# A change to a kernel

A Trainium2 kernel in Tile for eight cores. Each change is traced through the code before it is run; then its result is given, and at the end why.

## The reference

~~~python
import jax, jax.numpy as jnp
from jax import lax
import numpy as np
D_MODEL = 1024
BATCH = 1
SEQ = 512
DEPTH = 2
CHUNK = 64
SC_WIDTH = D_MODEL // 2
SC_KERNEL = 3
GLA_HEADS = 4
GLA_DK = D_MODEL // 2 // GLA_HEADS
GLA_DV = D_MODEL // GLA_HEADS
GLA_RANK = 16
GLA_GATE_NORM = 16.0
CF_KERNEL = 31
MLP_HIDDEN = 4 * D_MODEL
EPS = 1e-6
GLA_KEY = GLA_HEADS * GLA_DK
GLA_VAL = GLA_HEADS * GLA_DV
AB_SPLIT = (SC_WIDTH, SC_WIDTH, SC_WIDTH, GLA_KEY, GLA_KEY, GLA_VAL, GLA_VAL, GLA_RANK)
AB_IN = sum(AB_SPLIT)
AB_MIX = SC_WIDTH + GLA_VAL
kernel_name = "hybrid_shortconv_gla_conformer_trunk"
def rms_norm(x, g):
    xf = x.astype(jnp.float32)
    y = xf * lax.rsqrt(jnp.mean(jnp.square(xf), axis=-1, keepdims=True) + EPS)
    return (y * g.astype(jnp.float32)).astype(x.dtype)
def layer_norm(x, g, b):
    xf = x.astype(jnp.float32)
    mu = jnp.mean(xf, axis=-1, keepdims=True)
    xc = xf - mu
    y = xc * lax.rsqrt(jnp.mean(jnp.square(xc), axis=-1, keepdims=True) + EPS)
    return (y * g.astype(jnp.float32) + b.astype(jnp.float32)).astype(x.dtype)
def causal_depthwise_conv(x, w):
    K, C = w.shape
    return lax.conv_general_dilated(
        x, w[:, None, :].astype(x.dtype), window_strides=(1,), padding=[(K - 1, 0)],
        dimension_numbers=('NWC', 'WIO', 'NWC'), feature_group_count=C)
def split_cols(z, sizes):
    idx, acc = [], 0
    for s in sizes[:-1]:
        acc += s
        idx.append(acc)
    return jnp.split(z, idx, axis=-1)
def gla_chunked(q, k, v, gk, g_out, norm_g):
    B, T, _ = q.shape
    N = T // CHUNK
    out_dtype = v.dtype
    def heads(t, d):
        return t.reshape(B, N, CHUNK, GLA_HEADS, d).transpose(1, 0, 3, 2, 4).astype(jnp.float32)
    qh = heads(q, GLA_DK) * (GLA_DK ** -0.5)
    kh = heads(k, GLA_DK)
    vh = heads(v, GLA_DV)
    gh = heads(jax.nn.log_sigmoid(gk.astype(jnp.float32)) / GLA_GATE_NORM, GLA_DK)
    causal = jnp.tril(jnp.ones((CHUNK, CHUNK), dtype=bool))[None, None, :, :, None]
    def body(S, inp):
        qc, kc, vc, gc = inp
        b = jnp.cumsum(gc, axis=2)
        b_last = b[:, :, -1, :]
        o_inter = jnp.einsum('bhik,bhkv->bhiv', qc * jnp.exp(b), S)
        diff = b[:, :, :, None, :] - b[:, :, None, :, :]
        decay = jnp.where(causal, jnp.exp(jnp.minimum(diff, 0.0)), 0.0)
        attn = jnp.einsum('bhik,bhijk,bhjk->bhij', qc, decay, kc)
        o = o_inter + jnp.einsum('bhij,bhjv->bhiv', attn, vc)
        S_new = S * jnp.exp(b_last)[..., None] + jnp.einsum(
            'bhjk,bhjv->bhkv', kc * jnp.exp(b_last[:, :, None, :] - b), vc)
        return S_new, o
    S0 = jnp.zeros((B, GLA_HEADS, GLA_DK, GLA_DV), jnp.float32)
    _, o = lax.scan(body, S0, (qh, kh, vh, gh))
    o = o.transpose(1, 0, 3, 2, 4).reshape(B, T, GLA_HEADS, GLA_DV)
    o = rms_norm(o, norm_g) * jax.nn.silu(g_out.astype(jnp.float32).reshape(B, T, GLA_HEADS, GLA_DV))
    return o.reshape(B, T, GLA_VAL).astype(out_dtype)
def shortconv_gla_mixer(h, w_in, w_gk2, b_gk2, w_sc, gla_norm_g, w_out):
    z = h @ w_in
    sc_x, sc_b, sc_c, q, k, v, g_out, gk_lr = split_cols(z, AB_SPLIT)
    y_a = sc_b * causal_depthwise_conv(sc_c * sc_x, w_sc)
    gk = gk_lr @ w_gk2 + b_gk2
    y_b = gla_chunked(q, k, v, gk, g_out, gla_norm_g)
    return jnp.concatenate([y_a, y_b], axis=-1) @ w_out
def conformer_conv(h, w_pw1, b_pw1, w_dw, b_dw, ln_g, ln_b, w_pw2, b_pw2):
    u = h @ w_pw1 + b_pw1
    u1, u2 = jnp.split(u, 2, axis=-1)
    u = u1 * jax.nn.sigmoid(u2)
    d = causal_depthwise_conv(u, w_dw) + b_dw
    d = jax.nn.silu(layer_norm(d, ln_g, ln_b))
    return d @ w_pw2 + b_pw2
def setup_float32(seed: int = 0) -> dict:
    key = jax.random.key(0)
    ks = iter(jax.random.split(key, 32))
    ne = (DEPTH + 1) // 2
    no = DEPTH // 2
    D = D_MODEL
    def nrm(shape, scale):
        return jax.random.normal(next(ks), shape, jnp.float32) * scale
    def gain(shape):
        return 1.0 + nrm(shape, 0.02)
    return {
        "x": nrm((BATCH, SEQ, D), 1.0),
        "norm_mix_pre": gain((DEPTH, D)),
        "norm_mix_post": gain((DEPTH, D)),
        "norm_mlp_pre": gain((DEPTH, D)),
        "norm_mlp_post": gain((DEPTH, D)),
        "ab_w_in": nrm((ne, D, AB_IN), D ** -0.5),
        "gla_w_gk2": nrm((ne, GLA_RANK, GLA_KEY), GLA_RANK ** -0.5),
        "gla_b_gk2": nrm((ne, GLA_KEY), 0.01),
        "sc_w_conv": nrm((ne, SC_KERNEL, SC_WIDTH), SC_KERNEL ** -0.5),
        "gla_norm_g": gain((ne, GLA_DV)),
        "ab_w_out": nrm((ne, AB_MIX, D), AB_MIX ** -0.5),
        "cf_w_pw1": nrm((no, D, 2 * D), D ** -0.5),
        "cf_b_pw1": nrm((no, 2 * D), 0.01),
        "cf_w_dw": nrm((no, CF_KERNEL, D), CF_KERNEL ** -0.5),
        "cf_b_dw": nrm((no, D), 0.01),
        "cf_ln_g": gain((no, D)),
        "cf_ln_b": nrm((no, D), 0.01),
        "cf_w_pw2": nrm((no, D, D), D ** -0.5),
        "cf_b_pw2": nrm((no, D), 0.01),
        "mlp_w1": nrm((DEPTH, D, MLP_HIDDEN), D ** -0.5),
        "mlp_w2": nrm((DEPTH, MLP_HIDDEN, D), MLP_HIDDEN ** -0.5),
    }
def reference_float32(x, norm_mix_pre, norm_mix_post, norm_mlp_pre, norm_mlp_post,
              ab_w_in, gla_w_gk2, gla_b_gk2, sc_w_conv, gla_norm_g, ab_w_out,
              cf_w_pw1, cf_b_pw1, cf_w_dw, cf_b_dw, cf_ln_g, cf_ln_b, cf_w_pw2, cf_b_pw2,
              mlp_w1, mlp_w2):
    for layer in range(DEPTH):
        i = layer // 2
        h = rms_norm(x, norm_mix_pre[layer])
        if layer % 2 == 0:
            y = shortconv_gla_mixer(h, ab_w_in[i], gla_w_gk2[i], gla_b_gk2[i],
                                    sc_w_conv[i], gla_norm_g[i], ab_w_out[i])
        else:
            y = conformer_conv(h, cf_w_pw1[i], cf_b_pw1[i], cf_w_dw[i], cf_b_dw[i],
                               cf_ln_g[i], cf_ln_b[i], cf_w_pw2[i], cf_b_pw2[i])
        x = x + rms_norm(y, norm_mix_post[layer])
        h = rms_norm(x, norm_mlp_pre[layer])
        y = jnp.square(jax.nn.relu(h @ mlp_w1[layer])) @ mlp_w2[layer]
        x = x + rms_norm(y, norm_mlp_post[layer])
    return x
_drawn_inputs = setup_float32
def setup_float32(seed=0):
    import zlib
    import numpy as np
    out = dict(_drawn_inputs(seed))
    spreads = {}
    factors = {'norm_mix_post': 2.914,
     'norm_mlp_pre': 3.347,
     'norm_mlp_post': 10.866,
     'gla_b_gk2': 8.0,
     'gla_norm_g': 5.177,
     'cf_b_pw1': 8.0,
     'cf_b_dw': 5.486,
     'cf_ln_g': 24.762,
     'cf_ln_b': 49.831,
     'cf_b_pw2': 35.471}
    for name, (base, spread) in spreads.items():
        noise = np.random.default_rng([zlib.crc32(name.encode()), seed]).standard_normal(out[name].shape)
        drawn = base * np.exp(spread * noise) if base else spread * noise
        out[name] = __import__('jax').numpy.asarray(drawn.astype(out[name].dtype))
    for name, factor in factors.items():
        out[name] = (out[name] * factor).astype(out[name].dtype)
    return out
def setup_inputs():
    return {k: jnp.asarray(v).astype(jnp.bfloat16) for k, v in setup_float32(0).items()}
def reference(**inputs):
    out = reference_float32(**{k: v.astype(jnp.float32) for k, v in inputs.items()})
    return jax.tree.map(lambda v: v.astype(jnp.bfloat16), out)
~~~

## The kernel

This version passes the check below.

~~~python
import numpy as np
import concourse.tile as tile
import concourse.bass as bass
from concourse import mybir
BF = mybir.dt.bfloat16
F32 = mybir.dt.float32
A = mybir.ActivationFunctionType
Op = mybir.AluOpType
ALL = [list(range(8))]
EPS = 1e-6
def input_shard_spec():
    m = ("core_a", "core_b", "hbm")
    return {
        "mlp_w1": (None, None, m),
        "mlp_w2": (None, m, None),
        "cf_w_dw": (None, None, m),
        "cf_b_dw": (None, m),
    }
def kernel(tc, ins, outs):
    nc = tc.nc
    class Pinned:
        def __init__(self, eng):
            self.eng = eng
        def __getattr__(self, nm):
            f = getattr(self.eng, nm)
            def call(*a, **k):
                return tc.keep_in_program_order(f(*a, **k))
            return call
    V, S, P, T = Pinned(nc.vector), Pinned(nc.scalar), Pinned(nc.gpsimd), Pinned(nc.tensor)
    out = outs[0]
    pid = nc.sync.partition_id()
    half = pid // 4
    j = pid % 4
    ahalf = nc.scalar.partition_id() // 4
    vpid = nc.vector.partition_id()
    vj = vpid % 4
    flags_np = np.zeros((8, 128, 2), np.float32)
    flags_np[4:, :, 0] = 1.0
    flags_d = nc.inline_tensor(flags_np)
    ident_d = nc.inline_tensor(np.eye(128, dtype=np.float32))
    tri_np = np.zeros((128, 64), np.float32)
    for p in range(128):
        tri_np[p, (p % 64):] = 1.0
    tri_d = nc.inline_tensor(tri_np)
    import contextlib
    with contextlib.ExitStack() as st:
        sb = st.enter_context(tc.sbuf_pool(name="sb", bufs=1))
        pm = st.enter_context(tc.psum_pool(name="pm", bufs=4))
        px = st.enter_context(tc.psum_pool(name="px", bufs=2))
        py = st.enter_context(tc.psum_pool(name="py", bufs=1))
        alias = {"hf0_1": "hf0_0", "hf0_2": "hf0_0", "hf1_1": "hf1_0", "hf1_2": "hf1_0", "oall0": "w_p2", "oall1": "w1_0", "xc": "of", "sig": "sg", "hn": "u", "xt": "rsrc0", "junk2": "rsrc1", "onesf": "rdst0"}
        def tl(name, shape, dt=BF):
            return sb.tile(shape, dt, name=alias.get(name, name))
        def mm_bank(name="mm"):
            return pm.tile([128, 512], F32, name="mm")
        S.preload_act_table_set("natural_log_exp_and_others")
        L = nc.sync
        G = nc.gpsimd
        xt = tl("xt", [128, 2, 1024])
        L.dma_start(out=xt[:, 0], in_=ins["x"][0, bass.ds(half * 256, 128), :])
        S.dma_start(out=xt[:, 1], in_=ins["x"][0, bass.ds(ahalf * 256 + 128, 128), :])
        identf = tl("identf", [128, 128], F32)
        G.dma_start(out=identf[:], in_=ident_d[:])
        vrA = tl("vrA", [16, 128])
        G.memset(vrA[:], 0.0)
        G.dma_start(out=vrA[0:8, :], in_=ins["norm_mix_pre"][0:1, :].rearrange("l (c p) -> (l c) p", p=128))
        xh = tl("xh", [2, 1024])
        L.dma_start(out=xh[:], in_=ins["x"][0, 254:256, :])
        w_in = ins["ab_w_in"][0]
        def wcols(name, off, n, mul):
            t = tl(name, [128, 8, n])
            L.dma_start(out=t[:], in_=w_in[:, bass.ds(j * mul + off, n)].rearrange("(k p) c -> p k c", p=128))
            return t
        w_lr = tl("w_lr", [128, 8, 16])
        L.dma_start(out=w_lr[:], in_=w_in[:, 4608:4624].rearrange("(k p) c -> p k c", p=128))
        wgk2 = tl("wgk2", [16, 128])
        L.dma_start(out=wgk2[:], in_=ins["gla_w_gk2"][0, :, bass.ds(j * 128, 128)])
        L.dma_start(out=vrA[8:9, :], in_=ins["gla_b_gk2"][0:1, bass.ds(j * 128, 128)])
        w_k = wcols("w_k", 2048, 128, 128)
        w_v = wcols("w_v", 2560, 256, 256)
        w_q = wcols("w_q", 1536, 128, 128)
        vr = tl("vr", [128, 128])
        flags = tl("flags", [128, 2], F32)
        L.dma_start(out=flags[:], in_=flags_d[bass.ds(pid, 1)].rearrange("a p f -> (a p) f"))
        L.dma_start(out=vr[91:94, :], in_=ins["sc_w_conv"][0, :, bass.ds(j * 128, 128)])
        L.dma_start(out=vr[94:95, :], in_=ins["cf_b_pw1"][0:1, bass.ds(pid * 128, 128)])
        L.dma_start(out=vr[95:96, :], in_=ins["cf_b_pw1"][0:1, bass.ds(pid * 128 + 1024, 128)])
        w_g = wcols("w_g", 3584, 256, 256)
        w_sx = wcols("w_sx", 0, 128, 128)
        w_sc = wcols("w_sc", 1024, 128, 128)
        w_sb = wcols("w_sb", 512, 128, 128)
        tri = tl("tri", [128, 64], F32)
        G.dma_start(out=tri[:], in_=tri_d[:])
        for nm, r0 in (("norm_mix_pre", 0), ("norm_mix_post", 16), ("norm_mlp_pre", 32), ("norm_mlp_post", 48)):
            G.dma_start(out=vr[r0:r0 + 16, :], in_=ins[nm][:, :].rearrange("l (c p) -> (l c) p", p=128))
        for nm, r0, r in (("cf_ln_g", 64, 8), ("cf_ln_b", 72, 8), ("cf_b_pw2", 80, 8), ("gla_norm_g", 88, 2), ("gla_b_gk2", 90, 1)):
            src = ins[nm][:, 0:128 * r]
            G.dma_start(out=vr[r0:r0 + r, :], in_=src.rearrange("l (c p) -> (l c) p", p=128))
        G.dma_start(out=vr[96:97, :], in_=ins["cf_b_dw"][:, :])
        G.dma_start(out=vr[97:128, :], in_=ins["cf_w_dw"][0])
        bp2 = tl("bp2", [1, 1024])
        G.dma_start(out=bp2[:], in_=ins["cf_b_pw2"][:, :])
        w_o = tl("w_o", [128, 3, 1024])
        L.dma_start(out=w_o[:, 0], in_=ins["ab_w_out"][0, bass.ds(j * 128, 128), :])
        L.dma_start(out=w_o[:, 1:3], in_=ins["ab_w_out"][0, bass.ds(j * 256 + 512, 256), :].rearrange("(k p) c -> p k c", p=128))
        xr = tl("xr", [64, 1024])
        for h in range(2):
            L.dma_start(out=xr[h * 32:h * 32 + 32], in_=ins["x"][0, bass.ds(pid * 32 + h * 256, 32), :])
        def gate(t, src):
            if src is not None:
                P.tensor_copy(t, src)
        w1 = [tl(f"w1_{l}", [128, 8, 512]) for l in range(2)]
        w2 = [tl(f"w2_{l}", [128, 4, 1024]) for l in range(2)]
        w_p1 = tl("w_p1", [128, 2, 8, 128])
        w_p2 = tl("w_p2", [128, 8, 1024])
        def load_w1(l, src=None):
            for k in range(0, 8, 4):
                gate(w1[l][0:1, k, 0:1], src)
                L.dma_start(out=w1[l][:, k:k + 4], in_=ins["mlp_w1"][l, k * 128:(k + 4) * 128].rearrange("(k p) c -> p k c", p=128))
        def load_w2(l, src=None):
            for k in range(0, 4, 2):
                gate(w2[l][0:1, k, 0:1], src)
                L.dma_start(out=w2[l][:, k:k + 2], in_=ins["mlp_w2"][l, k * 128:(k + 2) * 128].rearrange("(k p) c -> p k c", p=128))
        def load_p1(src):
            for h in range(2):
                gate(w_p1[0:1, h, 0, 0:1], src)
                L.dma_start(out=w_p1[:, h], in_=ins["cf_w_pw1"][0, :, bass.ds(pid * 128 + h * 1024, 128)].rearrange("(k p) c -> p k c", p=128))
        def load_p2(src):
            for k in range(0, 8, 2):
                gate(w_p2[0:1, k, 0:1], src)
                L.dma_start(out=w_p2[:, k:k + 2], in_=ins["cf_w_pw2"][0, k * 128:(k + 2) * 128].rearrange("(k p) c -> p k c", p=128))
        ident = tl("ident", [128, 128])
        onesd = tl("onesd", [128, 128])
        V.memset(onesd[:], 1.0 / 1024)
        ones256 = tl("ones256", [128, 128])
        V.memset(ones256[:], 1.0 / 256)
        ones1 = tl("ones1", [1, 64])
        V.memset(ones1[:], 1.0)
        eps = tl("eps", [128, 1], F32)
        V.memset(eps[:], EPS)
        wz = tl("wz", [128, 512])
        V.memset(wz[:], 0.0)
        onesf = tl("onesf", [128, 256], F32)
        V.memset(onesf[:], 1.0)
        Gt = tl("Gt", [128, 257], F32)
        V.memset(Gt[:, 0:1], 0.0)
        c40 = tl("c40", [128, 1], F32)
        V.memset(c40[:], 40.0)
        vsel = tl("vsel", [128, 4], F32)
        V.memset(vsel[:], 0.0)
        vdum = tl("vdum", [128, 1], F32)
        V.tensor_copy(vdum[:], vsel[:, bass.ds(vj, 1)])
        ssq = tl("ssq", [128, 3], F32)
        KK = tl("KK", [128, 4, 4, 64])
        V.memset(KK[:], 0.0)
        def warm(n, rhs=None):
            d = mm_bank()
            for _ in range(n):
                T.matmul(d[:], lhsT=onesd[:], rhs=wz[:] if rhs is None else rhs, start=True, stop=True)
        warm(9)
        at = tl("at", [128, 2, 128])
        V.memset(at[:], 0.0)
        up = tl("up", [128, 30 + 512])
        V.memset(up[:, 0:30], 0.0)
        V.tensor_copy(ident[:], identf[:])
        vec = tl("vec", [128, 128], F32)
        vecb = tl("vecb", [128, 32])
        def bc(col, n=8, w=64):
            return vec[:, col:col + n].unsqueeze(2).broadcast_to([128, n, w])
        def bca(w):
            return veca[:, 0:8].unsqueeze(2).broadcast_to([128, 8, w])
        junk = tl("junk", [128, 1024])
        junk2 = tl("junk2", [128, 1024])
        rs = tl("rs", [128, 3], F32)
        hn = tl("hn", [128, 2, 1024])
        hh = tl("hh", [2, 1024])
        hT = tl("hT", [128, 8, 258])
        S.activation(junk[:], xt[:, 0], A.Square, accum_out=ssq[:, 0:1])
        V.scalar_tensor_tensor(out=junk2[:], in0=xt[:, 1], scalar=1.0, in1=xt[:, 1], op0=Op.mult, op1=Op.mult, accum_out=ssq[:, 1:2])
        S.activation(rs[:, 0:2], ssq[:, 0:2], A.Ln, scale=1.0 / 1024, bias=eps[:])
        S.activation(rs[:, 0:2], rs[:, 0:2], A.Exp, scale=-0.5)
        S.activation(junk[0:2], xh[:], A.Square, accum_out=ssq[0:2, 2:3])
        S.activation(rs[0:2, 2:3], ssq[0:2, 2:3], A.Ln, scale=1.0 / 1024, bias=eps[0:2])
        S.activation(rs[0:2, 2:3], rs[0:2, 2:3], A.Exp, scale=-0.5)
        vpa = px.tile([128, 16], BF, name="sm")
        T.transpose(vpa[:], vrA[:], ident[0:16, 0:16])
        veca = tl("veca", [128, 16], F32)
        V.tensor_copy(veca[:], vpa[:])
        for q in range(2):
            V.tensor_scalar(out=hn[:, q], in0=xt[:, q], scalar1=rs[:, q:q + 1], scalar2=None, op0=Op.mult)
        for q in range(2):
            tp = px.tile([128, 8, 128], BF, name="sm")
            for k in range(8):
                T.transpose(tp[:, k], hn[:, q, k * 128:(k + 1) * 128], ident[:])
            warm(2)
            V.tensor_tensor(out=hT[:, 0:5, 2 + q * 128:2 + (q + 1) * 128], in0=tp[:, 0:5], in1=veca[:, 0:5].unsqueeze(2).broadcast_to([128, 5, 128]), op=Op.mult)
            for k in range(5, 8):
                S.activation(hT[:, k, 2 + q * 128:2 + (q + 1) * 128], tp[:, k], A.Copy, scale=veca[:, k:k + 1])
        hr = hT[:, :, 2:258]
        def proj(o, w, c0=0, n=128, rhs=None):
            for k in range(8):
                T.matmul(o, lhsT=w[:, k, c0:c0 + n], rhs=(hr if rhs is None else rhs)[:, k], start=(k == 0), stop=(k == 7), skip_group_check=True)
            return o
        V.tensor_scalar(out=hh[:], in0=xh[:], scalar1=rs[0:2, 2:3], scalar2=flags[0:2, 0:1], op0=Op.mult, op1=Op.mult)
        lr_ps = proj(mm_bank()[0:16, 0:256], w_lr, 0, 16)
        lrT = tl("lrT", [16, 256])
        V.tensor_copy(lrT[:], lr_ps)
        gk_ps = mm_bank()[:, 0:256]
        T.matmul(gk_ps, lhsT=wgk2[:], rhs=lrT[:], start=True, stop=True)
        t1 = tl("t1", [128, 256], F32)
        xg = tl("xg", [128, 256], F32)
        S.activation(t1[:], gk_ps, A.Abs, bias=veca[:, 8:9])
        V.tensor_scalar(out=xg[:], in0=gk_ps, scalar1=veca[:, 8:9], scalar2=-160.0, op0=Op.add, op1=Op.max)
        S.activation(t1[:], t1[:], A.Exp, scale=-1.0)
        S.activation(t1[:], t1[:], A.Ln, bias=1.0)
        k_ps = proj(mm_bank()[:, 0:256], w_k)
        v_ps = mm_bank()[:].rearrange("p (b c) -> p b c", b=2)
        for tb in range(2):
            for k in range(8):
                T.matmul(v_ps[:, tb], lhsT=hr[:, k, tb * 128:(tb + 1) * 128], rhs=w_v[:, k], start=(k == 0), stop=(k == 7), skip_group_check=True)
        tph = px.tile([128, 8, 2], BF, name="sm")
        for k in range(8):
            T.transpose(tph[:, k], hh[:, k * 128:(k + 1) * 128], ident[0:2, 0:2])
        q_ps = proj(mm_bank()[:, 0:256], w_q)
        V.scalar_tensor_tensor(out=xg[:], in0=xg[:], scalar=0.0, in1=t1[:], op0=Op.min, op1=Op.subtract)
        V.tensor_tensor_scan(out=Gt[:, 1:257], data0=onesf[:], data1=xg[:], initial=0.0, op0=Op.mult, op1=Op.add)
        Gm = Gt[:, 1:257].rearrange("p (m i) -> p m i", i=16)
        ref = Gm[:, :, 7]
        refc = ref.rearrange("p (c s) -> p c s", c=4)
        gs = Gt[:, 0:256].rearrange("p (c i) -> p c i", i=64)[:, :, 0]
        ge = Gt[:, 1:257].rearrange("p (c i) -> p c i", i=64)[:, :, 63]
        D = tl("D", [128, 256], F32)
        sm = tl("sm_", [128, 132], F32)
        V.tensor_tensor(out=D[:].rearrange("p (m i) -> p m i", i=16), in0=Gm, in1=ref.unsqueeze(2).broadcast_to([128, 16, 16]), op=Op.subtract)
        Ek = tl("Ek", [128, 256], F32)
        S.activation(Ek[:], D[:], A.Exp, scale=-1.0 / 16)
        def c44(x):
            return x.unsqueeze(2).broadcast_to([128, 4, 4])
        def s4(o):
            return sm[:, o:o + 16].rearrange("p (c s) -> p c s", c=4)
        V.tensor_tensor(out=s4(32), in0=Gt[:, 256:257].unsqueeze(2).broadcast_to([128, 4, 4]), in1=refc, op=Op.subtract)
        V.tensor_tensor(out=s4(0), in0=refc, in1=c44(gs), op=Op.subtract)
        V.tensor_tensor(out=s4(16), in0=c44(ge), in1=refc, op=Op.subtract)
        V.tensor_copy(sm[:, 48:64], ref)
        V.tensor_tensor(out=sm[:, 128:132], in0=ge, in1=gs, op=Op.subtract)
        V.tensor_tensor(out=sm[:, 64:128].rearrange("p (c s r) -> p c s r", c=4, s=4), in0=refc.unsqueeze(3).broadcast_to([128, 4, 4, 4]), in1=refc.unsqueeze(2).broadcast_to([128, 4, 4, 4]), op=Op.subtract)
        V.tensor_scalar(out=sm[:, 64:128], in0=sm[:, 64:128], scalar1=0.0, scalar2=None, op0=Op.min)
        S.activation(sm[:], sm[:], A.Exp, scale=1.0 / 16)
        vsb = tl("vsb", [128, 2, 256])
        S.copy(vsb[:], v_ps)
        Eq = tl("Eq", [128, 256], F32)
        S.activation(Eq[:], D[:], A.Exp, scale=1.0 / 16)
        er, el, elE, erX, ec = sm[:, 0:16], sm[:, 16:32], sm[:, 32:48], sm[:, 48:64], sm[:, 128:132]
        dfac = sm[:, 64:128].rearrange("p (c s r) -> p c s r", c=4, s=4)
        def sub(x):
            return x[:].rearrange("p (m i) -> p m i", i=16)
        def b16(x):
            return x.unsqueeze(2).broadcast_to([128, 16, 16])
        kk = tl("kk", [128, 256])
        V.tensor_tensor(out=kk[:], in0=k_ps, in1=Ek[:], op=Op.mult)
        g_ps = mm_bank()[:].rearrange("p (b c) -> p b c", b=2)
        proj(g_ps[:, 0], w_g, 0)
        kdE = tl("kdE", [128, 256])
        V.tensor_tensor(out=sub(kdE), in0=sub(kk), in1=b16(elE), op=Op.mult)
        kd = tl("kd", [128, 256])
        V.tensor_tensor(out=sub(kd), in0=sub(kk), in1=b16(el), op=Op.mult)
        V.tensor_tensor(out=hT[:, :, 0:2], in0=tph[:], in1=bca(2), op=Op.mult)
        kk4 = kk[:].rearrange("p (c s i) -> p c s i", c=4, s=4)
        for s in range(2):
            P.tensor_tensor(out=KK[:, s, :, 0:16 * (s + 1)].rearrange("p c (s i) -> p c s i", i=16), in0=kk4[:, :, 0:s + 1],
                            in1=dfac[:, :, s, 0:s + 1].unsqueeze(3).broadcast_to([128, 4, s + 1, 16]), op=Op.mult)
        kdp = px.tile([128, 2, 128], BF, name="sm")
        for tb in range(2):
            T.transpose(kdp[:, tb], kdE[:, tb * 128:(tb + 1) * 128], ident[:])
        kdET = tl("kdET", [128, 2, 128])
        V.tensor_copy(kdET[:], kdp[:])
        kdp = px.tile([128, 2, 128], BF, name="sm")
        for tb in range(2):
            T.transpose(kdp[:, tb], kd[:, tb * 128:(tb + 1) * 128], ident[:])
        kdT = tl("kdT", [128, 2, 128])
        s_ps = py.tile([128, 256], F32, name="acc1")
        for tb in range(2):
            T.matmul(s_ps[:], lhsT=kdET[:, tb], rhs=vsb[:, tb], start=(tb == 0), stop=(tb == 1))
        Sout = tl("Sout", [128, 256])
        V.tensor_copy(Sout[:], s_ps[:])
        V.tensor_copy(kdT[:], kdp[:])
        vps = px.tile([128, 128], BF, name="sm")
        T.transpose(vps[:], vr[:], ident[:])
        S.copy(vec[:], vps[:])
        S.copy(vecb[:], vps[:, 96:128])
        dg3 = tl("dg3", [128, 3, 128])
        for i in range(3):
            P.tensor_scalar(out=dg3[:, i], in0=ident[:], scalar1=vec[:, 91 + i:92 + i], scalar2=None, op0=Op.mult)
        Srx = tl("Srx", [128, 8, 256])
        with tc.collective(replica_groups=ALL, shared_outs=[Srx[:]], sems=1) as cc:
            inc = cc.remote_dma_broadcast_einops(Srx[:], Sout[:], remote_sem=cc.sems[0], repeat="R p f -> S p R f")
            cc.wait_inc(cc.sems[0], inc, acquire=[Srx[:]])
        xres = tl("xres", [128, 8, 64], F32)
        xb2 = tl("xb2", [128, 8, 64])
        xg2 = tl("xg2", [128, 8, 64], F32)
        sq = tl("sq", [128, 8, 64])
        sqx = tl("sqx", [128, 8, 64])
        sx2 = tl("sx2", [128, 64], F32)
        st2 = tl("st2", [128, 8, 2, 64])
        yg = tl("yg", [128, 8, 64])
        ygg = tl("ygg", [128, 8, 64], F32)
        zz = tl("zz", [128, 8, 64], F32)
        tb_ = tl("tb_", [128, 8, 64], F32)
        lg = tl("lg", [128, 64], F32)
        r1 = tl("r1", [128, 64], F32)
        r1q = tl("r1q", [128, 64], F32)
        r2 = tl("r2", [128, 64], F32)
        m1 = tl("m1", [128, 64], F32)
        m2 = tl("m2", [128, 64], F32)
        HV = (slice(0, 4), slice(4, 8))
        def bk(r, n=4):
            return r[:].unsqueeze(1).broadcast_to([128, n, 64])
        def prep(gcol):
            S.activation(sqx[:], xres[:], A.Square)
            S.mul(xb2[:], xres[:], 2.0)
            if gcol is not None:
                V.tensor_tensor(out=xg2[:], in0=xres[:], in1=bc(gcol), op=Op.mult)
        def prep_pe():
            ps = px.tile([128, 64], F32, name="sm")
            for k in range(8):
                T.matmul(ps[:], lhsT=onesd[:], rhs=sqx[:, k], start=(k == 0), stop=(k == 7))
            S.copy(sx2[:], ps[:])
        def norms(ys2, gpost, gpre, nwarm=0):
            ps1 = px.tile([128, 64], F32, name="sm")
            if gpre is not None:
                ps2 = px.tile([128, 2, 64], F32, name="sm")
            for a, b, y in ys2:
                V.tensor_tensor(out=yg[:, a:b], in0=y, in1=bc(gpost + a, b - a), op=Op.mult)
                S.activation(sq[:, a:b], y, A.Square)
                if gpre is not None:
                    V.tensor_tensor(out=st2[:, a:b, 0], in0=xb2[:, a:b], in1=yg[:, a:b], op=Op.mult)
                    V.tensor_tensor(out=st2[:, a:b, 1], in0=yg[:, a:b], in1=yg[:, a:b], op=Op.mult)
                for k in range(a, b):
                    T.matmul(ps1[:], lhsT=onesd[:], rhs=sq[:, k], start=(k == 0), stop=(k == 7))
                if gpre is not None:
                    for k in range(a, b):
                        T.matmul(ps2[:], lhsT=onesd[:], rhs=st2[:, k], start=(k == 0), stop=(k == 7))
            S.activation(lg[:], ps1[:], A.Ln, bias=eps[:])
            S.activation(r1[:], lg[:], A.Exp, scale=-0.5)
            if gpre is None:
                return
            S.activation(r1q[:], lg[:], A.Exp, scale=-1.0)
            warm(nwarm, sq[:].rearrange("p k t -> p (k t)"))
            V.tensor_tensor(out=ygg[:], in0=yg[:], in1=bc(gpre), op=Op.mult)
            for h in range(2):
                P.tensor_tensor(out=zz[:, HV[h]], in0=ygg[:, HV[h]], in1=bk(r1), op=Op.mult)
            V.tensor_tensor(out=m1[:], in0=ps2[:, 0], in1=r1[:], op=Op.mult)
            V.tensor_tensor(out=m2[:], in0=ps2[:, 1], in1=r1q[:], op=Op.mult)
            V.tensor_tensor(out=m1[:], in0=m1[:], in1=sx2[:], op=Op.add)
            V.tensor_tensor(out=m1[:], in0=m1[:], in1=m2[:], op=Op.add)
            S.activation(r2[:], m1[:], A.Ln, bias=eps[:])
            S.activation(r2[:], r2[:], A.Exp, scale=-0.5)
        proj(g_ps[:, 1], w_g, 128)
        Sb = tl("Sb", [128, 3, 256])
        u02 = mm_bank()[:].rearrange("p (b c) -> p b c", b=2)
        u1 = mm_bank()[:, 0:256]
        T.matmul(u02[:, 0], lhsT=kdT[0:64, 0], rhs=vsb[0:64, 0], start=True, stop=True, skip_group_check=True)
        T.matmul(u1, lhsT=kdT[64:128, 0], rhs=vsb[64:128, 0], start=True, stop=True, skip_group_check=True)
        T.matmul(u02[:, 1], lhsT=kdT[0:64, 1], rhs=vsb[0:64, 1], start=True, stop=True, skip_group_check=True)
        qq = tl("qq", [128, 256])
        V.scalar_tensor_tensor(out=qq[:], in0=q_ps, scalar=float(128 ** -0.5), in1=Eq[:], op0=Op.mult, op1=Op.mult)
        for s in range(2, 4):
            V.tensor_tensor(out=KK[:, s, :, 0:16 * (s + 1)].rearrange("p c (s i) -> p c s i", i=16), in0=kk4[:, :, 0:s + 1],
                            in1=dfac[:, :, s, 0:s + 1].unsqueeze(3).broadcast_to([128, 4, s + 1, 16]), op=Op.mult)
        qb = tl("qb", [128, 256])
        V.tensor_tensor(out=sub(qb), in0=sub(qq), in1=b16(er), op=Op.mult)
        qx = tl("qx", [128, 256])
        V.tensor_tensor(out=sub(qx), in0=sub(qq), in1=b16(erX), op=Op.mult)
        V.tensor_copy(Sb[:, 0], u02[:, 0])
        V.scalar_tensor_tensor(out=Sb[:, 1], in0=Sb[:, 0], scalar=ec[:, 1:2], in1=u1, op0=Op.mult, op1=Op.add)
        V.scalar_tensor_tensor(out=Sb[:, 2], in0=Sb[:, 1], scalar=ec[:, 2:3], in1=u02[:, 1], op0=Op.mult, op1=Op.add)
        sgt = tl("sgt", [128, 2, 256], F32)
        S.activation(sgt[:], g_ps, A.Relu, bias=c40[:])
        S.activation(sgt[:], sgt[:], A.Exp, scale=-1.0, bias=c40[:])
        S.activation(sgt[:], sgt[:], A.Ln, bias=1.0)
        S.activation(sgt[:], sgt[:], A.Exp, scale=-1.0)
        sx = proj(mm_bank()[:, 0:258], w_sx, rhs=hT)
        sxs = tl("sxs", [128, 258], F32)
        S.copy(sxs[:], sx)
        at_ps = px.tile([128, 2, 64], F32, name="sm")
        for c in range(4):
            pb = (c % 2) * 64
            for s in range(4):
                T.matmul(at_ps[pb:pb + 64, c // 2, s * 16:(s + 1) * 16], lhsT=KK[:, s, c], rhs=qq[:, c * 64 + s * 16:c * 64 + (s + 1) * 16], start=True, stop=True)
        for h in range(2):
            hp = slice(h * 64, h * 64 + 64)
            V.tensor_tensor(out=at[hp, :, hp], in0=at_ps[hp], in1=tri[hp].unsqueeze(1).broadcast_to([64, 2, 64]), op=Op.mult)
        sc = proj(mm_bank()[:, 0:258], w_sc, rhs=hT)
        o_ps = [py.tile([128, 256], F32, name=f"acc{b}") for b in range(2)]
        for b in range(2):
            for tb in range(2):
                T.matmul(o_ps[b][:, tb * 128:(tb + 1) * 128], lhsT=vsb[:, tb, b * 128:(b + 1) * 128], rhs=at[:, tb], start=(tb == 0), stop=False, skip_group_check=True)
                for c in (2 * tb, 2 * tb + 1):
                    if c:
                        T.matmul(o_ps[b][:, c * 64:(c + 1) * 64], lhsT=Sb[:, c - 1, b * 128:(b + 1) * 128], rhs=qb[:, c * 64:(c + 1) * 64], start=False, stop=False, skip_group_check=True)
        load_w1(0, Srx[0:1, 0, 0:1])
        load_w2(0, Srx[0:1, 0, 0:1])
        Sin = tl("Sin", [128, 256])
        V.tensor_scalar(out=Sin[:], in0=Srx[:, bass.ds(vj, 1), :].rearrange("p a f -> p (a f)"), scalar1=flags[:, 0:1], scalar2=None, op0=Op.mult)
        for b in range(2):
            T.matmul(o_ps[b][:], lhsT=Sin[:, b * 128:(b + 1) * 128], rhs=qx[:], start=False, stop=True, skip_group_check=True)
        sg = tl("sg", [128, 2, 256], F32)
        for b in range(2):
            V.scalar_tensor_tensor(out=sg[:, b], in0=g_ps[:, b], scalar=vec[:, 88 + b:89 + b], in1=sgt[:, b], op0=Op.mult, op1=Op.mult)
        osq = tl("osq", [128, 2, 256])
        of = tl("of", [128, 2, 256], F32)
        for b in range(2):
            S.activation(osq[:, b], o_ps[b][:], A.Square)
        for b in (1, 0):
            V.tensor_tensor(out=of[:, b], in0=o_ps[b][:], in1=sg[:, b], op=Op.mult)
        oms = px.tile([128, 256], F32, name="sm")
        for b in range(2):
            T.matmul(oms[:], lhsT=ones256[:], rhs=osq[:, b], start=(b == 0), stop=(b == 1))
        cx = tl("cx", [128, 258])
        V.tensor_tensor(out=cx[:], in0=sc, in1=sxs[:], op=Op.mult)
        orr = tl("orr", [128, 256], F32)
        S.activation(orr[:], oms[:], A.Ln, bias=eps[:])
        S.activation(orr[:], orr[:], A.Exp, scale=-0.5)
        sbp = proj(mm_bank()[:, 0:256], w_sb)
        sbs = tl("sbs", [128, 256], F32)
        S.copy(sbs[:], sbp)
        ya = mm_bank()[:, 0:256]
        for i in range(3):
            T.matmul(ya, lhsT=dg3[:, i], rhs=cx[:, i:i + 256], start=(i == 0), stop=(i == 2))
        ys = tl("ys", [128, 3, 256])
        for b in range(2):
            V.tensor_tensor(out=ys[:, 1 + b], in0=of[:, b], in1=orr[:], op=Op.mult)
        V.tensor_tensor(out=ys[:, 0], in0=ya, in1=sbs[:], op=Op.mult)
        nag = [0]
        def fused(ys2, gpost, gpre, gnext, nwarm):
            n = nag[0]
            nag[0] += 1
            hs = [tl(f"hs{n}_{h}", [128, 4, 64]) for h in range(2)]
            hf = [tl(f"hf{h}_{n}", [128, 8, 4, 64]) for h in range(2)]
            with tc.collective(replica_groups=ALL, shared_outs=[hf[0][:], hf[1][:]], sems=2) as cc:
                norms(ys2, gpost, gpre, nwarm)
                for h in range(2):
                    V.tensor_tensor(out=zz[:, HV[h]], in0=zz[:, HV[h]], in1=xg2[:, HV[h]], op=Op.add)
                    V.tensor_tensor(out=hs[h][:], in0=zz[:, HV[h]], in1=bk(r2), op=Op.mult)
                    inc = cc.remote_dma_broadcast_einops(hf[h][:], hs[h][:], remote_sem=cc.sems[h], repeat="R p k t -> S p R k t")
                for h in range(2):
                    cc.wait_inc(cc.sems[h], inc, acquire=[hf[h][:]])
            def after():
                V.tensor_tensor(out=tb_[:], in0=yg[:], in1=bk(r1, 8), op=Op.mult)
                V.tensor_tensor(out=xres[:], in0=xres[:], in1=tb_[:], op=Op.add)
                prep(gnext)
            return hf, after
        PIECES = ((0, 4), (4, 6), (6, 8))
        def reduce_scatter(make, l):
            accs = [py.tile([128, 4, 64], F32, name=f"acc{h}") for h in range(2)]
            src = [tl(f"rsrc{i}", [128, 8, b - a, 64]) for i, (a, b) in enumerate(PIECES)]
            dst = [tl(f"rdst{i}", [128, 8, b - a, 64]) for i, (a, b) in enumerate(PIECES)]
            with tc.collective(replica_groups=ALL, shared_outs=[d[:] for d in dst], sems=len(PIECES)) as cc:
                incs = []
                for i, (a, b) in enumerate(PIECES):
                    for cb in range(a, b):
                        ps = mm_bank()
                        make(cb, ps)
                        o, pv = src[i][:, :, cb - a], ps[:].rearrange("p (s t) -> p s t", s=8)
                        if cb % 2:
                            S.copy(o, pv)
                        else:
                            V.tensor_copy(o, pv)
                    incs.append(cc.remote_dma_broadcast_einops(dst[i][:], src[i][:], remote_sem=cc.sems[i], rearrange="R p S c t -> S p R c t"))
                for i, (a, b) in enumerate(PIECES):
                    cc.wait_inc(cc.sems[i], incs[i], acquire=[dst[i][:]])
                    if i == 2:
                        accs.append(pm.tile([128, 4, 64], F32, name="mm"))
                    for r in range(8):
                        T.matmul(accs[i][:, 0:b - a], lhsT=ident[:], rhs=dst[i][:, r], start=(r == 0), stop=(r == 7), skip_group_check=True)
            return [(a, b, accs[i][:, 0:b - a]) for i, (a, b) in enumerate(PIECES)], dst[-1]
        def mlp(l, hf, after):
            u = sb.tile([128, 4, 512], BF, name="u")
            banks = [mm_bank() for _ in range(4)]
            for h in range(2):
                if h:
                    after()
                for hb in range(4):
                    for k in range(4):
                        T.matmul(banks[hb][:], lhsT=w1[l][:, 4 * h + k, hb * 128:(hb + 1) * 128], rhs=hf[h][:, :, k, :], start=(h == 0 and k == 0), stop=(h == 1 and k == 3))
            for hb in range(4):
                ur = sb.tile([128, 512], F32, name="ur", bufs=2)
                for t in ((0, 512),) if hb < 3 else ((0, 256), (256, 512)):
                    t = slice(*t)
                    S.activation(ur[:, t], banks[hb][:, t], A.Relu)
                    V.tensor_tensor(out=u[:, hb, t], in0=ur[:, t], in1=ur[:, t], op=Op.mult)
            def make(cb, ps):
                if cb == 1:
                    prep_pe()
                for hb in range(4):
                    T.matmul(ps[:], lhsT=w2[l][:, hb, cb * 128:(cb + 1) * 128], rhs=u[:, hb], start=(hb == 0), stop=(hb == 3))
            return reduce_scatter(make, l)
        xrp = px.tile([128, 8, 64], BF, name="sm")
        for k in range(8):
            T.transpose(xrp[:, k], xr[:, k * 128:(k + 1) * 128], ident[0:64, 0:64])
        accs = [py.tile([128, 4, 2, 32], F32, name=f"acc{h}") for h in range(2)]
        osrc = [tl(f"osrc{i}", [128, 8, 4, 32]) for i in range(2)]
        odst = [tl(f"odst{i}", [128, 8, 4, 32]) for i in range(2)]
        with tc.collective(replica_groups=ALL, shared_outs=[d[:] for d in odst], sems=2) as cc:
            for i in range(2):
                for c2 in range(2):
                    ps = mm_bank()
                    for c in range(2):
                        cb = 4 * i + 2 * c2 + c
                        for b in (1, 2, 0):
                            T.matmul(ps[:, c * 256:(c + 1) * 256], lhsT=w_o[:, b, cb * 128:(cb + 1) * 128], rhs=ys[:, b], start=(b == 1), stop=(b == 0))
                    pv = ps[:].rearrange("p (c s t) -> p c s t", c=2, s=8)
                    ov = osrc[i][:, :, 2 * c2:2 * c2 + 2].rearrange("p s c t -> p c s t")
                    if c2:
                        S.copy(ov, pv)
                    else:
                        V.tensor_copy(ov, pv)
                inc = cc.remote_dma_broadcast_einops(odst[i][:], osrc[i][:], remote_sem=cc.sems[i], rearrange="R p S c t -> S p R c t")
            V.tensor_copy(xres[:], xrp[:])
            prep(32)
            warm(4)
            prep_pe()
            warm(2)
            for i in range(2):
                cc.wait_inc(cc.sems[i], inc, acquire=[odst[i][:]])
                for h in range(2):
                    for r in range(4):
                        T.matmul(accs[i][:, :, h], lhsT=ident[:], rhs=odst[i][:, 4 * h + r], start=(r == 0), stop=(r == 3), skip_group_check=True)
        hf, after = fused([(4 * i, 4 * i + 4, x[:].rearrange("p c h t -> p c (h t)")) for i, x in enumerate(accs)], 16, 32, 8, 18)
        load_p1(hf[0][0:1, 0, 0, 0:1])
        load_p2(hf[0][0:1, 0, 0, 0:1])
        diag = tl("diag", [128, 31, 128])
        def after_diag():
            after()
            for k in range(0, 31, 8):
                n = min(8, 31 - k)
                P.tensor_tensor(out=diag[:, k:k + n], in0=ident[:].unsqueeze(1).broadcast_to([128, n, 128]), in1=vecb[:, 1 + k:1 + k + n].unsqueeze(2).broadcast_to([128, n, 128]), op=Op.mult)
        ysum, last = mlp(0, hf, after_diag)
        load_w1(1, last[0:1, 0, 0, 0:1])
        hf, after = fused(ysum, 48, 8, 40, 18)
        ups = [mm_bank(), mm_bank()]
        for h in range(2):
            for q in (1, 0):
                for k in range(4):
                    T.matmul(ups[q][:], lhsT=w_p1[:, q, 4 * h + k], rhs=hf[h][:, :, k, :], start=(h == 0 and k == 0), stop=(h == 1 and k == 3))
        sig = tl("sig", [128, 2, 8, 32], F32)
        late = after
        def tv(ps, h):
            return ps[:].rearrange("p (r h t) -> p h r t", r=8, h=2)[:, h]
        cps = [mm_bank(), mm_bank()]
        dsrc = tl("dsrc", [128, 8, 2, 32])
        ddst = tl("ddst", [128, 8, 64])
        with tc.collective(replica_groups=ALL, shared_outs=[ddst[:]], sems=1) as cc:
            for h in range(2):
                S.activation(sig[:, h], tv(ups[1], h), A.Sigmoid, bias=vec[:, 95:96])
                V.scalar_tensor_tensor(out=up[:, 30 + 256 * h:286 + 256 * h].rearrange("p (r t) -> p r t", t=32), in0=tv(ups[0], h), scalar=vec[:, 94:95], in1=sig[:, h], op0=Op.add, op1=Op.mult)
            S.preload_act_table_set("natural_log_exp_and_others")
            late()
            for h in range(2):
                if h:
                    prep_pe()
                for k in range(31):
                    T.matmul(cps[h][:, 0:256], lhsT=diag[:, k], rhs=up[:, 256 * h + k:256 * h + k + 256], start=(k == 0), stop=(k == 30))
                V.tensor_scalar(out=dsrc[:, :, h], in0=cps[h][:, 0:256].rearrange("p (s t) -> p s t", s=8), scalar1=vec[:, 96:97], scalar2=None, op0=Op.add)
            inc = cc.remote_dma_broadcast_einops(ddst[:], dsrc[:].rearrange("p s h t -> p s (h t)"), remote_sem=cc.sems[0], rearrange="R p S t -> S p R t")
            cc.wait_inc(cc.sems[0], inc, acquire=[ddst[:]])
        load_w2(1, ddst[0:1, 0, 0:1])
        warm(3)
        mu = px.tile([128, 64], F32, name="sm")
        for k in range(8):
            T.matmul(mu[:], lhsT=onesd[:], rhs=ddst[:, k], start=(k == 0), stop=(k == 7))
        warm(3)
        xc = tl("xc", [128, 8, 64], F32)
        vps_ = px.tile([128, 64], F32, name="sm")
        for h in range(2):
            V.tensor_tensor(out=xc[:, HV[h]], in0=ddst[:, HV[h]], in1=mu[:].unsqueeze(1).broadcast_to([128, 4, 64]), op=Op.subtract)
            S.activation(sq[:, HV[h]], xc[:, HV[h]], A.Square)
            for k in range(4 * h, 4 * h + 4):
                T.matmul(vps_[:], lhsT=onesd[:], rhs=sq[:, k], start=(k == 0), stop=(k == 7))
        V.tensor_tensor(out=xc[:, HV[0]], in0=xc[:, HV[0]], in1=bc(64, 4), op=Op.mult)
        P.tensor_tensor(out=xc[:, HV[1]], in0=xc[:, HV[1]], in1=bc(68, 4), op=Op.mult)
        S.activation(r1[:], vps_[:], A.Ln, bias=eps[:])
        S.activation(r1[:], r1[:], A.Exp, scale=-0.5)
        accs = [py.tile([128, 4, 64], F32, name=f"acc{h}") for h in range(2)]
        for c in range(8):
            T.matmul(accs[c // 4][:, c % 4], lhsT=bp2[:, c * 128:(c + 1) * 128], rhs=ones1[:], start=(c % 4 == 0), stop=False, skip_group_check=True)
        warm(5)
        sl = tl("sl", [128, 8, 64])
        for h in range(2):
            E = P if h else V
            E.tensor_tensor(out=xc[:, HV[h]], in0=xc[:, HV[h]], in1=bk(r1), op=Op.mult)
            E.tensor_tensor(out=xc[:, HV[h]], in0=xc[:, HV[h]], in1=bc(72 + 4 * h, 4), op=Op.add)
            S.activation(sl[:, HV[h]], xc[:, HV[h]], A.Silu)
            for c in range(8):
                for k in range(4 * h, 4 * h + 4):
                    T.matmul(accs[c // 4][:, c % 4], lhsT=w_p2[:, k, c * 128:(c + 1) * 128], rhs=sl[:, k], start=False, stop=(k == 7), skip_group_check=True)
        S.preload_act_table_set("natural_log_exp_and_others")
        hf, after = fused([(4 * i, 4 * i + 4, x[:]) for i, x in enumerate(accs)], 24, 40, None, 18)
        ysum, _ = mlp(1, hf, after)
        norms(ysum, 56, None)
        xo = tl("xo", [128, 8, 64])
        oall = [tl(f"oall{h}", [64, 8, 512]) for h in range(2)]
        orow = [tl(f"orow{h}", [64, 512]) for h in range(2)]
        with tc.collective(replica_groups=ALL, shared_outs=[oall[0][:], oall[1][:]], sems=2) as cc:
            for h in range(2):
                V.tensor_tensor(out=tb_[:, HV[h]], in0=yg[:, HV[h]], in1=bk(r1), op=Op.mult)
                V.tensor_tensor(out=xo[:, HV[h]], in0=xres[:, HV[h]], in1=tb_[:, HV[h]], op=Op.add)
                ops = px.tile([64, 4, 128], BF, name="sm")
                for k in range(4):
                    T.transpose(ops[:, k], xo[:, 4 * h + k], ident[:])
                V.tensor_copy(orow[h][:], ops[:].rearrange("p k c -> p (k c)"))
                inc = cc.remote_dma_broadcast_einops(oall[h][:], orow[h][:], remote_sem=cc.sems[h], repeat="R p f -> S p R f")
            for h in range(2):
                cc.wait_inc(cc.sems[h], inc, acquire=[oall[h][:]])
        for h in range(2):
            for q in range(2):
                (L if q else S).dma_start(out=out[0, q * 256:(q + 1) * 256, h * 512:(h + 1) * 512].rearrange("(r t) c -> t r c", t=32), in_=oall[h][q * 32:(q + 1) * 32])
~~~

## The check

Each version is built for the chip and then run in the instruction-level simulator with its race detector on. The run must end, and the outputs must be finite and agree with the reference within bounds. A version can fail by a data race, a semaphore race, a deadlock, NaN or inf, wrong values, a read of memory that it has not written, or a refusal by the build. The simulator fills memory that was never written with NaN and refuses most reads of bytes that still belong to an earlier tile. Tile gives a tile its slot at its first write; tiles of one tag take their slots in the order in which the code first writes them, while other ready work may be reordered; a deadlock over slots is found when the kernel is built.

## Change 1, to the kernel above

~~~diff
--- before.py
+++ after.py
@@ -42,6 +42,10 @@
     for p in range(128):
         tri_np[p, (p % 64):] = 1.0
     tri_d = nc.inline_tensor(tri_np)
+    fold_np = np.zeros((128, 32), np.float32)
+    for p in range(128):
+        fold_np[p, p % 32] = 1.0
+    fold_d = nc.inline_tensor(fold_np)
     import contextlib
     with contextlib.ExitStack() as st:
         sb = st.enter_context(tc.sbuf_pool(name="sb", bufs=1))
@@ -91,6 +95,9 @@
         w_sb = wcols("w_sb", 512, 128, 128)
         tri = tl("tri", [128, 64], F32)
         G.dma_start(out=tri[:], in_=tri_d[:])
+        foldf = tl("foldf", [128, 32], F32)
+        G.dma_start(out=foldf[:], in_=fold_d[:])
+        fold = tl("fold", [128, 32])
         for nm, r0 in (("norm_mix_pre", 0), ("norm_mix_post", 16), ("norm_mlp_pre", 32), ("norm_mlp_post", 48)):
             G.dma_start(out=vr[r0:r0 + 16, :], in_=ins[nm][:, :].rearrange("l (c p) -> (l c) p", p=128))
         for nm, r0, r in (("cf_ln_g", 64, 8), ("cf_ln_b", 72, 8), ("cf_b_pw2", 80, 8), ("gla_norm_g", 88, 2), ("gla_b_gk2", 90, 1)):
@@ -450,7 +457,7 @@
                 V.tensor_tensor(out=xres[:], in0=xres[:], in1=tb_[:], op=Op.add)
                 prep(gnext)
             return hf, after
-        PIECES = ((0, 4), (4, 6), (6, 8))
+        PIECES = ((0, 4), (4, 6), (6, 7), (7, 8))
         def reduce_scatter(make, l):
             accs = [py.tile([128, 4, 64], F32, name=f"acc{h}") for h in range(2)]
             src = [tl(f"rsrc{i}", [128, 8, b - a, 64]) for i, (a, b) in enumerate(PIECES)]
@@ -459,8 +466,16 @@
                 incs = []
                 for i, (a, b) in enumerate(PIECES):
                     for cb in range(a, b):
-                        ps = mm_bank()
-                        make(cb, ps)
+                        if cb == 0:
+                            pre = [mm_bank(), mm_bank()]
+                            for hbs in (range(3), range(3, 4)):
+                                for q in range(2):
+                                    make(q, pre[q], hbs)
+                        elif cb > 1:
+                            ps = mm_bank()
+                            make(cb, ps, range(4))
+                        if cb < 2:
+                            ps = pre[cb]
                         o, pv = src[i][:, :, cb - a], ps[:].rearrange("p (s t) -> p s t", s=8)
                         if cb % 2:
                             S.copy(o, pv)
@@ -469,7 +484,7 @@
                     incs.append(cc.remote_dma_broadcast_einops(dst[i][:], src[i][:], remote_sem=cc.sems[i], rearrange="R p S c t -> S p R c t"))
                 for i, (a, b) in enumerate(PIECES):
                     cc.wait_inc(cc.sems[i], incs[i], acquire=[dst[i][:]])
-                    if i == 2:
+                    if i >= 2:
                         accs.append(pm.tile([128, 4, 64], F32, name="mm"))
                     for r in range(8):
                         T.matmul(accs[i][:, 0:b - a], lhsT=ident[:], rhs=dst[i][:, r], start=(r == 0), stop=(r == 7), skip_group_check=True)
@@ -489,10 +504,10 @@
                     t = slice(*t)
                     S.activation(ur[:, t], banks[hb][:, t], A.Relu)
                     V.tensor_tensor(out=u[:, hb, t], in0=ur[:, t], in1=ur[:, t], op=Op.mult)
-            def make(cb, ps):
-                if cb == 1:
+            def make(cb, ps, hbs):
+                if cb == 2:
                     prep_pe()
-                for hb in range(4):
+                for hb in hbs:
                     T.matmul(ps[:], lhsT=w2[l][:, hb, cb * 128:(cb + 1) * 128], rhs=u[:, hb], start=(hb == 0), stop=(hb == 3))
             return reduce_scatter(make, l)
         xrp = px.tile([128, 8, 64], BF, name="sm")
@@ -529,12 +544,11 @@
         hf, after = fused([(4 * i, 4 * i + 4, x[:].rearrange("p c h t -> p c (h t)")) for i, x in enumerate(accs)], 16, 32, 8, 18)
         load_p1(hf[0][0:1, 0, 0, 0:1])
         load_p2(hf[0][0:1, 0, 0, 0:1])
-        diag = tl("diag", [128, 31, 128])
+        diag = tl("diag", [128, 31, 32])
         def after_diag():
             after()
-            for k in range(0, 31, 8):
-                n = min(8, 31 - k)
-                P.tensor_tensor(out=diag[:, k:k + n], in0=ident[:].unsqueeze(1).broadcast_to([128, n, 128]), in1=vecb[:, 1 + k:1 + k + n].unsqueeze(2).broadcast_to([128, n, 128]), op=Op.mult)
+            P.tensor_copy(fold[:], foldf[:])
+            P.tensor_tensor(out=diag[:], in0=fold[:].unsqueeze(1).broadcast_to([128, 31, 32]), in1=vecb[:, 1:32].unsqueeze(2).broadcast_to([128, 31, 32]), op=Op.mult)
         ysum, last = mlp(0, hf, after_diag)
         load_w1(1, last[0:1, 0, 0, 0:1])
         hf, after = fused(ysum, 48, 8, 40, 18)
@@ -547,7 +561,8 @@
         late = after
         def tv(ps, h):
             return ps[:].rearrange("p (r h t) -> p h r t", r=8, h=2)[:, h]
-        cps = [mm_bank(), mm_bank()]
+        cps = [mm_bank() for _ in range(4)]
+        cev = tl("cev", [128, 4, 512])
         dsrc = tl("dsrc", [128, 8, 2, 32])
         ddst = tl("ddst", [128, 8, 64])
         with tc.collective(replica_groups=ALL, shared_outs=[ddst[:]], sems=1) as cc:
@@ -555,21 +570,28 @@
                 S.activation(sig[:, h], tv(ups[1], h), A.Sigmoid, bias=vec[:, 95:96])
                 V.scalar_tensor_tensor(out=up[:, 30 + 256 * h:286 + 256 * h].rearrange("p (r t) -> p r t", t=32), in0=tv(ups[0], h), scalar=vec[:, 94:95], in1=sig[:, h], op0=Op.add, op1=Op.mult)
             S.preload_act_table_set("natural_log_exp_and_others")
-            late()
-            for h in range(2):
-                if h:
-                    prep_pe()
-                for k in range(31):
-                    T.matmul(cps[h][:, 0:256], lhsT=diag[:, k], rhs=up[:, 256 * h + k:256 * h + k + 256], start=(k == 0), stop=(k == 30))
-                V.tensor_scalar(out=dsrc[:, :, h], in0=cps[h][:, 0:256].rearrange("p (s t) -> p s t", s=8), scalar1=vec[:, 96:97], scalar2=None, op0=Op.add)
+            for t in range(31):
+                for g in range(4):
+                    c = t % 4
+                    T.matmul(cps[g][32 * c:32 * c + 32, :], lhsT=diag[32 * g:32 * g + 32, t, :], rhs=up[32 * g:32 * g + 32, t:t + 512],
+                             start=(t < 4), stop=(t >= 27), skip_group_check=True, tile_position=(32 * g, 32 * c))
+            for g in range(4):
+                if g % 2:
+                    S.copy(cev[:, g], cps[g][:])
+                else:
+                    V.tensor_copy(cev[:, g], cps[g][:])
+            dps = py.tile([128, 512], F32, name="acc0")
+            for g in range(4):
+                T.matmul(dps[32 * g:32 * g + 32, :], lhsT=fold[:], rhs=cev[:, g], start=True, stop=True, skip_group_check=True, tile_position=(0, 32 * g))
+            V.tensor_scalar(out=dsrc[:].rearrange("p s h t -> p h s t"), in0=dps[:].rearrange("p (h s t) -> p h s t", h=2, s=8), scalar1=vec[:, 96:97], scalar2=None, op0=Op.add)
             inc = cc.remote_dma_broadcast_einops(ddst[:], dsrc[:].rearrange("p s h t -> p s (h t)"), remote_sem=cc.sems[0], rearrange="R p S t -> S p R t")
             cc.wait_inc(cc.sems[0], inc, acquire=[ddst[:]])
+        warm(6)
         load_w2(1, ddst[0:1, 0, 0:1])
-        warm(3)
         mu = px.tile([128, 64], F32, name="sm")
         for k in range(8):
             T.matmul(mu[:], lhsT=onesd[:], rhs=ddst[:, k], start=(k == 0), stop=(k == 7))
-        warm(3)
+        warm(4)
         xc = tl("xc", [128, 8, 64], F32)
         vps_ = px.tile([128, 64], F32, name="sm")
         for h in range(2):
@@ -584,7 +606,7 @@
         accs = [py.tile([128, 4, 64], F32, name=f"acc{h}") for h in range(2)]
         for c in range(8):
             T.matmul(accs[c // 4][:, c % 4], lhsT=bp2[:, c * 128:(c + 1) * 128], rhs=ones1[:], start=(c % 4 == 0), stop=False, skip_group_check=True)
-        warm(5)
+        warm(8)
         sl = tl("sl", [128, 8, 64])
         for h in range(2):
             E = P if h else V
@@ -595,6 +617,8 @@
                 for k in range(4 * h, 4 * h + 4):
                     T.matmul(accs[c // 4][:, c % 4], lhsT=w_p2[:, k, c * 128:(c + 1) * 128], rhs=sl[:, k], start=False, stop=(k == 7), skip_group_check=True)
         S.preload_act_table_set("natural_log_exp_and_others")
+        late()
+        prep_pe()
         hf, after = fused([(4 * i, 4 * i + 4, x[:]) for i, x in enumerate(accs)], 24, 40, None, 18)
         ysum, _ = mlp(1, hf, after)
         norms(ysum, 56, None)
~~~

### Trace

**Step 1. The hunks in order.**
- `fold_np`/`fold_d`: a [128,32] constant, 1 where p % 32 equals the column.
- `foldf` (F32, DMA) and `fold` (BF): new SBUF tags.
- `PIECES`: four pieces, so tags `rsrc3` and `rdst3` are new, `rsrc2`/`rdst2` halve, and `sems` becomes 4.
- Piece loop: blocks 0 and 1 use `pre`, two "mm" banks, with the matmuls split by `hbs`.
- `if i >= 2`: two accumulators come from `pm`.
- `make(cb, ps, hbs)`: `prep_pe` moves to cb 2.
- `diag`: [128,31,128] becomes [128,31,32], built from `fold`.
- `cps`: four "mm" banks; `cev` [128,4,512] is new.
- Convolution: 124 tiled matmuls, four evacuations, a fold into `dps` (tag "acc0"), one biased evacuation. `late()` and `prep_pe()` leave this place.
- `warm` counts change, and one moves before `load_w2`.
- `late()` and `prep_pe()` appear after the second `preload_act_table_set`, before `fused`.

**Step 2. Constants and `diag`.** Who writes `fold` before its first read? `P.tensor_copy(fold[:], foldf[:])` in `after_diag`, just ahead of the product that reads it; `foldf` is written by its DMA. `vecb` holds columns 96..127 of `vec`, so `vecb[:, 1:32]` is rows 97..127, the 31 taps. `diag[p,t,c]` is then tap t of channel p where p % 32 == c. All operands lie in SBUF, as GpSimd needs. Space: `diag` falls from 7936 to 1984 bytes per partition, `cev` adds 4096, `foldf` 128 and `fold` 64, while the pieces keep their total. The sum shrinks.

**Step 3. Four pieces.** Indices: `accs` starts with two, i=2 appends index 2, i=3 appends index 3, and each `accs[i]` exists before its matmul. Widths are 4, 2, 1, 1. `norms` walks a..b as 0-4, 4-6, 6-7, 7-8, so k=0 starts and k=7 stops both sums. `last` is [128,8,1,64], and `last[0:1, 0, 0, 0:1]` is inside it. Each piece has its own semaphore and its own `incs[i]`.

**Step 4. Blocks 0 and 1, and "mm" slots.** `banks` holds all four slots. `pre[0]` needs one back, which the Relu reads of `banks[0]` give. Does that read wait on anything in `pre`? No, it waits on the first-layer matmuls. `pre[1]` follows `banks[1]` likewise. Matmuls run q0 hb 0,1,2; q1 hb 0,1,2; q0 hb 3; q1 hb 3. hb=0 starts and hb=3 stops, and the two groups lie in different banks, so neither start clears the other's bits. Block 2 takes the slot of `banks[2]`, and block 7 one freed by an earlier evacuation. The two late accumulators hold two slots until `norms` reads them, and its `warm` comes after those reads with two slots spare. No cycle appears.

`prep_pe` at cb=2 reads `sqx`, which `after()` filled through `prep` before any `make` call. It writes `sx2` before `fused` reads it.

**Step 5. The tiled convolution.** For t=0, c=0: group g reads `diag[32g:32g+32, 0, :]` and `up[32g:32g+32, 0:512]`, and writes `cps[g][0:32]`. Contraction is 32 rows and output is 32 partitions; `tile_position` (32g, 32c) matches the operands' start partitions, as the Trainium skill's TensorE page requires. At t=15, c=3. At t=30 the slice ends at 542, exactly the width of `up`.

Can a start clear another group? On the PSUM page a starting matmul clears the bank only on the quadrants it writes. For t=0..3 each c starts its own quadrant once. The stops at t=27..30 fall on c=3,0,1,2, each quadrant's last trip. Do two row tiles meet in one bank? Group g owns `cps[g]`, so row tiles always use different banks. Column tiles of one bank hold disjoint quadrants.

Slots: `cps` needs four banks while `ups` holds two; `ups` is released by the sigmoid and `up` writes, which precede the matmuls through `up` anyway.

**Step 6. Fold and evacuation.** All 128 partitions of each `cps[g]` were written, so `cev[:, g]` is complete. The fold matmul contracts 128 rows into partitions 32g..32g+31 of `dps`, tile (0, 32g), summing partitions with equal p % 32: the four residues c of one channel. Starts again touch separate quadrants. `dps` is 2 KiB, one bank; the earlier "acc0" was read in `fused`, and the later one follows the read of `dps`. The output view [128,2,8,32] matches `(h s t)` = 512 and column 256h+32s+t. `vec[:, 96:97]` is `cf_b_dw`. The convolution is right, with one additional bf16 rounding of partial sums.

**Step 7. The moved `late()`.** `late = after` is the closure from `fused(ysum, 48, 8, 40, 18)`. It runs:
`V.tensor_tensor(out=tb_[:], in0=yg[:], in1=bk(r1, 8), op=Op.mult)` and then adds `tb_` to `xres`.
It needs `yg` and `r1` as that `norms` left them, with `r1` = exp(-0.5·Ln(mean square + eps)) of layer 0's MLP output.

Before the change it ran ahead of the convolution. Does anything between the old place and the new one write them? `yg` is written only in `norms`, so it survives. But `r1` is the single SBUF tile `r1`, and the layer norm writes it:
`S.activation(r1[:], vps_[:], A.Ln, bias=eps[:])`
`S.activation(r1[:], r1[:], A.Exp, scale=-0.5)`
Both lines now precede `late()` in program order. Tile orders these writes before the read, so there is no race: on every schedule `late()` reads the layer norm's reciprocal deviation.

**Step 8. Size of the error.** Layer 0's MLP input carries gain about 3.35, so `relu` squared has rms near 14, and with w2 at 4096^-0.5 the output has rms near 14: the right `r1` is about 0.07. The convolution output has deviation near 0.5, so the `r1` found is about 2. The residual term, with post gain about 10.9, is then some 25 times too large per token. `xres` feeds `xg2`, `xb2`, `sqx` and the final sum into `xo`, so the output moves far beyond rounding. Squares of values in the hundreds stay finite, and the logarithm inputs stay positive: no NaN or infinity arises.

**Step 9. Remaining places.** After `late()`, `prep(40)` fills `sqx`, `xb2` and `xg2` before `prep_pe` and `fused` read them. The `sm` slots used by `mu` and `vps_` were read before this `prep_pe`. The `warm` matmuls take free "mm" slots once `cps` is evacuated.

**Step 10. Weighing.** The tiling, the banks, the slots, the space and the four-piece scatter all close. The one finding is the moved `late()` reading `r1` after the layer norm has replaced it, which is certain on every schedule and raises no ordering error. The forecast is a run that ends with finite outputs far from the reference.

Verdict before the run: it gives wrong values (chance of passing: 3 in 100).

### Result

The version gave wrong values.

~~~text
AssertionError: relative error 1.757878e+01 > 2e-2
assert 17.57878370736132 < 0.02
~~~

## Trying a fix

Step 7 found this fault: the relative error 1.757878e+01 against 2e-2 fits `late()` reading `r1` after the layer norm replaced it. The repair can keep both reciprocals alive; a separate layer norm tile does so and leaves `late()` where change 1 put it.

~~~diff
--- before.py
+++ after.py
@@ -602,6 +602,7 @@
         V.tensor_tensor(out=xc[:, HV[0]], in0=xc[:, HV[0]], in1=bc(64, 4), op=Op.mult)
         P.tensor_tensor(out=xc[:, HV[1]], in0=xc[:, HV[1]], in1=bc(68, 4), op=Op.mult)
-        S.activation(r1[:], vps_[:], A.Ln, bias=eps[:])
-        S.activation(r1[:], r1[:], A.Exp, scale=-0.5)
+        rln = tl("rln", [128, 64], F32)
+        S.activation(rln[:], vps_[:], A.Ln, bias=eps[:])
+        S.activation(rln[:], rln[:], A.Exp, scale=-0.5)
         accs = [py.tile([128, 4, 64], F32, name=f"acc{h}") for h in range(2)]
         for c in range(8):
@@ -611,5 +612,5 @@
         for h in range(2):
             E = P if h else V
-            E.tensor_tensor(out=xc[:, HV[h]], in0=xc[:, HV[h]], in1=bk(r1), op=Op.mult)
+            E.tensor_tensor(out=xc[:, HV[h]], in0=xc[:, HV[h]], in1=bk(rln), op=Op.mult)
             E.tensor_tensor(out=xc[:, HV[h]], in0=xc[:, HV[h]], in1=bc(72 + 4 * h, 4), op=Op.add)
             S.activation(sl[:, HV[h]], xc[:, HV[h]], A.Silu)
~~~

The layer norm writes and reads only `rln`, so `r1` and `yg` still hold the values of `fused(ysum, 48, 8, 40, 18)` when `late()` runs, and the next `norms` writes them afterwards. The new tile costs 256 bytes per partition, less than the change freed. A second numerical fault could hide behind the large error, but the convolution indices and the fold close, and one more bfloat16 rounding should stay within 2e-2. Chance of passing: 93 in 100.

The patched version passed the check.

The pass confirms that a separate `rln` is enough, and that no second fault hides behind the error in the simulator; the patched version was not run on a chip. The patch cures the fault and keeps every part of change 1, for one more small SBUF tile. Calling `late()` just before the layer norm's `A.Ln` line would also mend it, at the cost of the late position that the change chose.

## Why change 1 failed

Tile keeps a write and any other access to the same bytes of a tile in the order of the code, so a read placed after two writes of those bytes gets the later one and no race is raised. The rule comes from Tile's dependency tracking and from the code.

Before the change the same layer-norm lines were harmless, because `late()` ran ahead of the convolution. A chip should give wrong values too (not run), because the dataflow itself is wrong.

The trace in hindsight. The forecast before the run was right, and step 7 decided it by asking what the moved `late()` reads. The "second `preload_act_table_set`" of step 1 counts the calls shown in the hunks; it is the third call in the kernel. Step 8's factor of about 25 is an estimate from the gains; the measured relative error agrees with its size but does not confirm the factor. The patched version keeps the tiled convolution, the four pieces and the late `prep_pe()`, so the doubts closed in steps 3 to 6 and 9 are settled for the simulator.

To carry over. When a deferred closure such as `late()` is moved past other code, list every tile that it reads or writes. Search the skipped lines for a write to a tile that it reads, and for a read or a write of a tile that it writes. Tile orders such accesses as the code now has them, so where the tile that is read was already written, as `r1` was, a fault of this kind shows as wrong values and not as a race.
